# A change to a kernel

A Trainium2 kernel in raw Bass. Each change is traced through the code before it is run; then its result is given, and at the end why.

## The inputs

From the reference program:

~~~python
D_MODEL = 1024
BATCH = 1
SEQ = 256
DEPTH = 2
CONV_WIDTH = 512
CONV_HEADS = 8
CONV_HEAD_DIM = CONV_WIDTH // CONV_HEADS
CONV_K = 3
GMLP_WIDTH = 512
GMLP_HEADS = 4
GMLP_HEAD_DIM = GMLP_WIDTH // GMLP_HEADS
CHUNK = 128
MIX_WIDTH = CONV_WIDTH + GMLP_WIDTH
IN_PROJ_WIDTH = 3 * CONV_WIDTH + 2 * GMLP_WIDTH
D_FF_DENSE = 2816
N_EXPERTS = 8
TOP_K = 2
D_FF_EXPERT = 3584
N_DENSE = (DEPTH + 1) // 2
N_MOE = DEPTH // 2
ALPHA = (2 * DEPTH) ** 0.25
BETA = (8 * DEPTH) ** -0.25
LN_EPS = 1e-5
RMS_EPS = 1e-6
kernel_name = "hybrid_conv_sgu_moe_deepnorm"
_drawn_inputs = setup_inputs
def setup_inputs(seed: int = 0) -> dict:
    key = jax.random.key(seed)
    ks = jax.random.split(key, 24)
    n = jax.random.normal
    f32 = jnp.float32
    return {
        "x": n(ks[0], (BATCH, SEQ, D_MODEL), f32),
        "w_in": n(ks[1], (DEPTH, D_MODEL, IN_PROJ_WIDTH), f32) * D_MODEL ** -0.5,
        "conv_w": n(ks[2], (DEPTH, CONV_K, CONV_WIDTH), f32) * CONV_K ** -0.5,
        "v_g": 1.0 + 0.01 * n(ks[3], (DEPTH, GMLP_WIDTH), f32),
        "v_b": 0.01 * n(ks[4], (DEPTH, GMLP_WIDTH), f32),
        "w_s": n(ks[5], (DEPTH, GMLP_HEADS, CHUNK, CHUNK), f32) * CHUNK ** -0.5,
        "b_s": 1.0 + 0.01 * n(ks[6], (DEPTH, GMLP_HEADS, CHUNK), f32),
        "out_g": 1.0 + 0.01 * n(ks[7], (DEPTH, MIX_WIDTH), f32),
        "w_out": n(ks[8], (DEPTH, MIX_WIDTH, D_MODEL), f32) * (BETA * MIX_WIDTH ** -0.5),
        "ln1_g": 1.0 + 0.01 * n(ks[9], (DEPTH, D_MODEL), f32),
        "ln1_b": 0.01 * n(ks[10], (DEPTH, D_MODEL), f32),
        "ln2_g": 1.0 + 0.01 * n(ks[11], (DEPTH, D_MODEL), f32),
        "ln2_b": 0.01 * n(ks[12], (DEPTH, D_MODEL), f32),
        "w_gate": n(ks[13], (N_DENSE, D_MODEL, D_FF_DENSE), f32) * D_MODEL ** -0.5,
        "w_up": n(ks[14], (N_DENSE, D_MODEL, D_FF_DENSE), f32) * D_MODEL ** -0.5,
        "w_down": n(ks[15], (N_DENSE, D_FF_DENSE, D_MODEL), f32) * (BETA * D_FF_DENSE ** -0.5),
        "w_router": n(ks[16], (N_MOE, D_MODEL, N_EXPERTS), f32) * D_MODEL ** -0.5,
        "we_gate": n(ks[17], (N_MOE, N_EXPERTS, D_MODEL, D_FF_EXPERT), f32) * D_MODEL ** -0.5,
        "we_up": n(ks[18], (N_MOE, N_EXPERTS, D_MODEL, D_FF_EXPERT), f32) * D_MODEL ** -0.5,
        "we_down": n(ks[19], (N_MOE, N_EXPERTS, D_FF_EXPERT, D_MODEL), f32) * (BETA * D_FF_EXPERT ** -0.5),
    }
def setup_inputs(seed=0):
    import zlib
    import numpy as np
    out = dict(_drawn_inputs(seed))
    spreads = {}
    factors = {'v_g': 8.0,
     'v_b': 8.0,
     'b_s': 8.0,
     'out_g': 8.0,
     'ln1_g': 3.076,
     'ln1_b': 2.963,
     'ln2_g': 3.458,
     'ln2_b': 3.134}
    for name, (base, spread) in spreads.items():
        noise = np.random.default_rng([zlib.crc32(name.encode()), seed]).standard_normal(out[name].shape)
        drawn = base * np.exp(spread * noise) if base else spread * noise
        out[name] = __import__('jax').numpy.asarray(drawn.astype(out[name].dtype))
    for name, factor in factors.items():
        out[name] = (out[name] * factor).astype(out[name].dtype)
    return out
~~~

## The kernel

This version passes the check below. Parts that the changes do not touch are left out, as marked.

~~~python
import concourse.bass as bass
from concourse import mybir
from contextlib import ExitStack
P = 128
BANK = 512
DEPTH = 2
ALPHA = (2 * DEPTH) ** 0.25
LN_EPS = 1e-5
RMS_EPS = 1e-6
TOP_K = 2
def hybrid_trunk_kernel(nc, x_in, w_in, conv_w, v_g, v_b, w_s, b_s, out_g, w_out, ln1_g, ln1_b, ln2_g, ln2_b,
                        w_gate, w_up, w_down, w_router, we_gate, we_up, we_down, out):
# ... lines 13 to 18 left out
    ds = bass.ds
    _, TOK, D = x_in.shape
    NT = TOK // P
    KD = D // P
# ... lines 23 to 27 left out
    E = we_gate.shape[1]
    FF_D = w_gate.shape[2]
    FF_E = we_gate.shape[3]
# ... lines 31 to 35 left out
    COL = 512
    MIX = 2 * 5 + 4
    GROUPS = FF_D // HALF
    STEPS = FF_E // COL
    E_PIECES = 6 * STEPS
    DENSE_AT = MIX
    MIX1_AT = DENSE_AT + 3 * GROUPS
    MOE_AT = MIX1_AT + MIX
# ... lines 44 to 53 left out
    def step_down(s):
        return step_at(s + 1) + 4 if s < STEPS - 1 else E_PIECES - 2
    ctx = ExitStack()
    with ctx:
        def sb(name, shape, dt=f32):
            return ctx.enter_context(nc.sbuf_tensor(name, shape, dt))
        def sem(name):
            return ctx.enter_context(nc.semaphore(name))
# ... lines 62 to 69 left out
        hT_hi = sb("hT_hi", [P, 4 * TOK], f32r)
        hT_lo = sb("hT_lo", [P, 4 * TOK], f32r)
        pick = sb("pick", [P, NT, TOK], f32r)
        pickT = sb("pickT", [P, NT, TOK], f32r)
# ... lines 74 to 78 left out
        ident = sb("ident", [P, P])
        mean_conv = sb("mean_conv", [P, P])
        mean_gmlp = sb("mean_gmlp", [P, P])
        before = sb("before", [P, P])
# ... lines 83 to 108 left out
        xT_hi, xT_lo, y_hi, y_lo, xg_hi, xg_lo = (
            a[:, :].rearrange("p (k t) -> p k t", k=KD) for a in (t_hi, t_lo, a_hi, a_lo, a_hi, a_lo))
        x_hi, x_lo, ys_hi, ys_lo = (
# ... lines 112 to 123 left out
        combine = small[:, 112:128].rearrange("p (n e) -> p n e", n=NT)
# ... lines 125 to 135 left out
        LN_C = [O_G + DEPTH * KD * (1 + i) for i in range(4)]
# ... lines 137 to 139 left out
        def out_g_col(l, c):
            return chan[:, O_G + l * KD + c:O_G + l * KD + c + 1]
        def ln_col(which, l, k):
            i = LN_C[which] + l * KD + k
            return chan[:, i:i + 1]
        accp = ctx.enter_context(nc.psum_tensor("accp", [P, 4, BANK], f32))
        turn = ctx.enter_context(nc.psum_tensor("turn", [P, 4, BANK], f32))
        acc_half = accp[:, :, :].rearrange("p b (c s) -> p (b c) s", c=2)
        turn_half = turn[:, :, :].rearrange("p b (c s) -> p (b c) s", c=2)
        def tile_sum(n):
            return accp[:, 2 * n:2 * n + 2, :].rearrange("p b c -> p (b c)")
        slot_filled = [sem(f"slot_filled{i}") for i in range(RING)]
        low_affine = [sem(f"low_affine{n}") for n in range(NT)]
        high_affine = [sem(f"high_affine{n}") for n in range(NT)]
        x1_product, x1_affine = sem("x1_product"), sem("x1_affine")
        vrows_reloaded, ln_reloaded = sem("vrows_reloaded"), sem("ln_reloaded")
        hi_done, split_done, piece_used = sem("hi_done"), sem("split_done"), sem("piece_used")
        x_loaded, ws_loaded, chan_loaded, vrows_loaded, bs_loaded, ln_loaded, wr_loaded = (
            sem(n) for n in ("x_loaded", "ws_loaded", "chan_loaded", "vrows_loaded", "bs_loaded", "ln_loaded",
                             "wr_loaded"))
        ident_zero, ident_ready, consts_ready, before_ones, ws_masked, mean_conv_ready = (
            sem(n) for n in ("ident_zero", "ident_ready", "consts_ready", "before_ones", "ws_masked",
                             "mean_conv_ready"))
        x_transposed, ws_transposed, chan_transposed = sem("x_transposed"), sem("ws_transposed"), sem("chan_transposed")
        wsT_ready, chan_ready, xT_hi_ready, xT_ready = (
            sem(n) for n in ("wsT_ready", "chan_ready", "xT_hi_ready", "xT_ready"))
        z_done, v_gelu, v_var, v_rstd, v_ready, cg_ready, q_ready, zb_ready, y_conv_raw = (
            sem(n) for n in ("z_done", "v_gelu", "v_var", "v_rstd", "v_ready", "cg_ready", "q_ready", "zb_ready",
                             "y_conv_raw"))
        u_gelu, y_gmlp_raw, conv_squared, gmlp_squared = (
            sem(n) for n in ("u_gelu", "y_gmlp_raw", "conv_squared", "gmlp_squared"))
        conv_mean, gmlp_mean, rms_log, rms_ready, y_normed, y_hi_ready, y_ready = (
            sem(n) for n in ("conv_mean", "gmlp_mean", "rms_log", "rms_ready", "y_normed", "y_hi_ready", "y_ready"))
        sum_done, ln_var, ln_rstd, ln_coef, ln_norm, x_affine, affine_step = (
            sem(n) for n in ("sum_done", "ln_var", "ln_rstd", "ln_coef", "ln_norm", "x_affine", "affine_step"))
        silu_ready, h_whole, h_hi_ready, h_ready = (sem(n) for n in ("silu_ready", "h_whole", "h_hi_ready", "h_ready"))
# ... lines 176 to 183 stand in the diff
        out_ready, out_written, dve_step = sem("out_ready"), sem("out_written"), sem("dve_step")
        def upto(p, e=0):
# ... lines 186 to 191 stand in the diff
            def load(p, src, e=0):
                if p >= RING:
                    sp.wait_ge(split_done, upto(p - RING, e))
                dst = raw[:, p % RING, :].rearrange("p (k f) -> p k f", k=src.shape[1])
                sp.dma_start(dst, src).then_inc(slot_filled[p % RING], 16)
            def columns(w, c0):
                return w[:, c0:c0 + HALF].rearrange("(k p) f -> p k f", p=P)
            def rows(w, r0):
                return w[r0:r0 + HALF, :].rearrange("(j p) d -> p j d", p=P)
            def mixer(at, l, between):
                for i, c0 in enumerate((CW, 2 * CW, 3 * CW + GW, 0, 3 * CW)):
                    for half in range(2):
                        load(at + 2 * i + half, columns(w_in[l], c0 + half * HALF))
                    between(i)
                for i in range(4):
                    load(at + 10 + i, rows(w_out[l], i * HALF))
            def small_inputs(i):
                if i == 0:
                    sp.dma_start(ws_raw, w_s.rearrange("l h t s -> t (l h) s")).then_inc(ws_loaded, 16)
                if i == 1:
                    for j, a in enumerate((v_g, v_b)):
# ... lines 213 to 215 left out
                if i == 4:
                    for j, a in enumerate((ln1_g, ln1_b)):
# ... lines 218 to 227 left out
            with sp.Fori(0, E) as e:
                wg, wu, wd = (w[0, ds(e, 1)].rearrange("o (k p) f -> p (o k) f", p=P) for w in (we_gate, we_up, we_down))
                for s in range(STEPS + 1):
                    if s < STEPS:
                        for i, w in enumerate((wg, wu)):
                            for half in range(2):
                                load(MOE_AT + step_at(s) + 2 * i + half,
                                     w[:, half * KD // 2:(half + 1) * KD // 2, s * COL:(s + 1) * COL], e)
                    if s:
                        for half in range(2):
                            j0 = 4 * (s - 1) + 2 * half
                            load(MOE_AT + step_down(s - 1) + half, wd[:, j0:j0 + 2, :], e)
# ... lines 240 to 244 left out
        def _(pool):
            nc.gpsimd.memset(ident[:], 0.0).then_inc(ident_zero, 1)
# ... lines 247 to 268 left out
            def layer_norm(number, following):
# ... lines 270 to 272 left out
                for n in range(NT if number < 2 else 1):
                    pool.wait_ge(x_transposed, transposed(number + 1, n))
                    nc.gpsimd.tensor_tensor(x[:, n, :], x[:, n, :], ln_rows[:, 0, :],
                                            ALU.mult).then_inc(affine_step, 1)
                    pool.wait_ge(affine_step, NT * number + n + 1)
                    nc.gpsimd.tensor_tensor(x[:, n, :], x[:, n, :], ln_rows[:, 1, :], ALU.add).then_inc(x_affine, 1)
# ... lines 279 to 294 left out
            for n in range(NT):
                pool.wait_ge(x_lo_ready, n + 1)
                nc.gpsimd.tensor_scalar(x[:, n, :], x[:, n, :], ALPHA, None, ALU.mult).then_inc(acc_added, 1)
# ... lines 298 to 300 left out
        def _(act):
# ... lines 302 to 308 left out
            def split_hi(p, e=0):
                act.wait_ge(slot_filled[p % RING], e * (16 * TURNS) + 16 * (p // RING + 1))
                if p >= PARTS:
                    act.wait_ge(piece_used, upto(p - PARTS, e))
                nc.scalar.copy(w_hi[:, p % PARTS, :], raw[:, p % RING, :]).then_inc(hi_done, 1)
            def splits(first, last, e=0):
                for p in range(first, last + 1):
                    split_hi(p, e)
            def used(p, e=0):
                act.wait_ge(piece_used, upto(p, e))
            def round_xT(build, n, half, source):
                nc.scalar.copy(xT_hi[:, 4 * half:4 * half + 4, n * P:(n + 1) * P], source).then_inc(xT_hi_ready, 1)
# ... lines 321 to 334 left out
            def normalise(number):
                for n in range(NT):
                    act.wait_ge(ln_coef, NT * number + n + 1)
                    for half in range(2):
                        cols = slice(half * D // 2, (half + 1) * D // 2)
# ... lines 340 to 346 left out
            for l in range(DEPTH):
                at = l * MIX1_AT
                for i in range(2):
                    used(at + i)
                    nc.scalar.copy(cg[:, 2 * i:2 * i + 2, :],
                                   turn_half[:, 4 + 2 * i:6 + 2 * i, :]).then_inc(cg_ready, 1)
                    split_hi(at + 3 + i)
                splits(at + 5, at + 7)
                for n in range(NT):
                    used(at + 5)
                    nc.scalar.activation(v[:, n, :], accp[:, n, :], ACT.Gelu).then_inc(v_gelu, 1)
# ... lines 358 to 389 left out
                roots(1, gmlp_mean, turn_half[:, 4:8, :], zb2)
                round_y(1)
                splits(at + 13, at + 14)
                if l == 0:
# ... lines 394 to 396 left out
                    splits(at + 15, at + 16)
                    for j in range(GROUPS):
                        if 0 < j < GROUPS - 1:
                            split_hi(dense_gate(j + 1))
                        used(dense_up(j))
                        nc.scalar.activation(silu_buf[:, j % 2], turn_half[:, 4 * (j % 2):4 * (j % 2) + 2, :],
# ... lines 403 to 408 left out
                        nc.scalar.copy(h_hi[:, j % 2], h_buf[:, j % 2]).then_inc(h_hi_ready, 1)
# ... lines 410 to 413 left out
                    splits(MIX1_AT + 1, MIX1_AT + 2)
                else:
                    normalise(2)
                    transposed_hi(3, 0, 1)
                    splits(MOE_AT + 1, MOE_AT + 2)
            act.wait_ge(gap_ready, 1)
            nc.scalar.activation(exp_gap, gap, ACT.Exp).then_inc(gap_exp, 1)
            for n in range(NT):
                act.wait_ge(x1_affine if n else x_affine, 1 if n else NT * 2 + 1)
                nc.scalar.copy(x_hi[:, n, :], x[:, n, :]).then_inc(x_hi_ready, 1)
            act.wait_ge(counts_ready, 1)
            def expert(e, tiles):
                def split_e(first, last):
                    splits(MOE_AT + first, MOE_AT + last, e)
                def silu_step(s):
                    used(MOE_AT + step_at(s) + 1, e)
                    if tiles == 1:
                        nc.scalar.activation(silu_e[:, s % 2, :], turn[:, 2 * (s % 2), :],
                                             ACT.Silu).then_inc(e_silu, 1)
                    else:
                        nc.scalar.activation(silu_e, turn[:, 0:4:2, :], ACT.Silu).then_inc(e_silu, 1)
                def round_h(s):
                    act.wait_ge(e_hT, e * STEPS + (s + 1))
                    if tiles == 1:
                        nc.scalar.copy(hT_hi[:, (s % 2) * BANK:(s % 2 + 1) * BANK],
                                       accp[:, 2 + s % 2, :]).then_inc(e_hT_hi, 1)
# ... lines 440 to 452 stand in the diff
                for s in range(1, STEPS):
                    b = step_at(s)
                    split_e(b, b + 3)
                    silu_step(s)
                    if tiles == 1:
                        round_h(s - 1)
# ... lines 459 to 478 stand in the diff
            def step(ins):
                steps[0] += 1
                ins.then_inc(dve_step, 1)
                dve.wait_ge(dve_step, steps[0])
            def rest_of(out, whole, hi):
                return nc.vector.tensor_tensor(out, whole, hi.bitcast(f32), ALU.subtract)
            def split_lo(p, e=0):
                dve.wait_ge(hi_done, upto(p, e))
                rest_of(w_lo[:, p % PARTS, :], raw[:, p % RING, :], w_hi[:, p % PARTS, :]).then_inc(split_done, 1)
            def splits(first, last, e=0):
                for p in range(first, last + 1):
                    split_lo(p, e)
            def used(p, e=0):
                dve.wait_ge(piece_used, upto(p, e))
            def rest_of_xT(build, n, half, source):
                dve.wait_ge(xT_hi_ready, transposed(build, n, half))
                at = slice(n * P, (n + 1) * P)
                rest_of(xT_lo[:, 4 * half:4 * half + 4, at], source,
                        xT_hi[:, 4 * half:4 * half + 4, at]).then_inc(xT_ready, 1)
            def transposed_rest(build, which, l):
                for n in range(NT):
                    at = slice(n * P, (n + 1) * P)
                    for half in range(n, 2):
                        dve.wait_ge(x_transposed, transposed(build, n, half))
                        for k in range(4):
                            i = 4 * half + k
                            last = nc.vector.tensor_scalar(xT[:, i, at], turn[:, 2 * n + half, k * P:(k + 1) * P],
                                                           ln_col(which, l, i), ln_col(which + 1, l, i),
                                                           ALU.mult, ALU.add)
# ... lines 508 to 519 left out
            def coefficients(number, n):
                dve.wait_ge(ln_rstd, NT * number + n + 1)
                nc.vector.scalar_tensor_tensor(out=shift[:, n:n + 1], in0=mv[n][:, 0:1], scalar=-1.0,
                                               in1=rstd[:, 2 + n:3 + n], op0=ALU.mult, op1=ALU.mult).then_inc(ln_coef, 1)
            def layer_norm(number, last_piece):
                for n in range(NT):
                    if number:
                        dve.wait_ge(x_affine, NT * (number - 1) + n + 1)
                    for half in range(2):
# ... lines 529 to 532 left out
                        cols = slice(half * BANK, (half + 1) * BANK)
# ... lines 534 to 541 left out
            def choose(e):
# ... lines 543 to 545 left out
                last.then_inc(pick_ready, 1)
# ... lines 547 to 555 left out
            for l in range(DEPTH):
# ... lines 557 to 559 left out
                if l == 0:
                    dve.wait_ge(chan_transposed, 1)
                    nc.vector.tensor_copy(chan[:], accp[:, 1, 0:N_CHAN]).then_inc(chan_ready, 1)
# ... lines 563 to 565 left out
                for i in range(2):
# ... lines 567 to 569 left out
                    nc.vector.tensor_tensor(q[:, 2 * i:2 * i + 2, 2:], turn_half[:, 2 * i:2 * i + 2, :],
                                            cg[:, 2 * i:2 * i + 2, :], ALU.mult).then_inc(q_ready, 1)
# ... lines 572 to 578 left out
                for k in range(1, TAPS):
                    for c in range(CB):
                        last = nc.vector.scalar_tensor_tensor(out=conv[:, c, :], in0=q[:, c, k:k + TOK],
# ... lines 582 to 586 left out
                for n in range(NT):
# ... lines 588 to 593 left out
                    nc.vector.tensor_tensor(v[:, n, :], v[:, n, :], v_rows[:, 1, :], ALU.add).then_inc(v_ready, 1)
                    if n == 0:
                        split_lo(at + 8)
                for i in range(2):
                    used(at + 6 + i)
                    nc.vector.tensor_tensor(y[:, 2 * i:2 * i + 2, :], turn_half[:, 4 + 2 * i:6 + 2 * i, :],
                                            conv[:, 2 * i:2 * i + 2, :], ALU.mult).then_inc(y_conv_raw, 1)
                splits(at + 9, at + 11)
                def over_rms(group, buf):
                    c0 = CB * group
                    for i in range(2):
                        dve.wait_ge(rms_ready, 4 * l + 2 * group + i + 1)
                        for c in (2 * i, 2 * i + 1):
                            last = nc.vector.scalar_tensor_tensor(out=y[:, c0 + c, :], in0=y[:, c0 + c, :],
# ... lines 608 to 610 left out
                def rest_of_y(group):
                    c0 = CB * group
                    dve.wait_ge(y_hi_ready, 2 * l + group + 1)
                    rest_of(y_lo[:, c0:c0 + CB, :], y[:, c0:c0 + CB, :], y_hi[:, c0:c0 + CB, :]).then_inc(y_ready, 1)
# ... lines 615 to 618 left out
                for i in range(2):
                    for n in range(NT):
                        last = nc.vector.tensor_tensor(zb[:, 2 * i:2 * i + 2, n, :],
# ... lines 622 to 626 left out
                for i in range(2):
                    dve.wait_ge(u_gelu, 2 * l + i + 1)
                    nc.vector.tensor_tensor(y[:, CB + 2 * i:CB + 2 * i + 2, :], y[:, CB + 2 * i:CB + 2 * i + 2, :],
                                            zb2[:, 2 * i:2 * i + 2, :], ALU.mult).then_inc(y_gmlp_raw, 1)
# ... lines 631 to 635 left out
                if l == 0:
# ... lines 637 to 639 left out
                    for j in range(GROUPS):
# ... lines 641 to 643 left out
                        nc.vector.tensor_tensor(h_buf[:, j % 2], turn_half[:, 4 * (j % 2) + 2:4 * (j % 2) + 4, :],
                                                silu_buf[:, j % 2], ALU.mult).then_inc(h_whole, 1)
# ... lines 646 to 650 left out
                        rest_of(h_lo[:, j % 2], h_buf[:, j % 2], h_hi[:, j % 2]).then_inc(h_ready, 1)
# ... lines 652 to 656 left out
                else:
# ... lines 658 to 660 left out
                    nc.vector.tensor_tensor(x[:, 1, :], x[:, 1, :], ln_rows[:, 0, :], ALU.mult).then_inc(x1_product, 1)
                    dve.wait_ge(x1_product, 1)
                    nc.vector.tensor_tensor(x[:, 1, :], x[:, 1, :], ln_rows[:, 1, :], ALU.add).then_inc(x1_affine, 1)
# ... lines 664 to 666 left out
            step(nc.vector.tensor_copy(logits, accp[:, 0, 0:NT * E].rearrange("p (n e) -> p n e", n=NT)))
            for values, peak, chosen in ((logits, top, first_oh), (rest, top2, second_oh)):
                if values is rest:
                    step(nc.vector.scalar_tensor_tensor(out=rest, in0=first_oh, scalar=-3.0e38, in1=logits,
                                                        op0=ALU.mult, op1=ALU.add))
                step(nc.vector.tensor_reduce(peak, values, X, ALU.max))
                step(nc.vector.tensor_tensor(tmp_e, values, bcast(peak), ALU.is_equal))
                step(nc.vector.tensor_tensor(tmp_e, tmp_e, rank[:], ALU.mult))
                step(nc.vector.tensor_reduce(best, tmp_e, X, ALU.max))
                step(nc.vector.tensor_tensor(chosen, tmp_e, bcast(best), ALU.is_equal))
            nc.vector.tensor_tensor(mask, first_oh, second_oh, ALU.add).then_inc(mask_ready, 1)
            nc.vector.tensor_tensor(gap, top2, top, ALU.subtract).then_inc(gap_ready, 1)
            splits(MOE_AT + 1, MOE_AT + 2)
# ... lines 680 to 682 left out
            step(nc.vector.tensor_tensor(g_second, exp_gap, g_first, ALU.mult))
            nc.vector.tensor_tensor(combine, first_oh, bcast(g_first), ALU.mult)
            step(nc.vector.tensor_tensor(tmp_e, second_oh, bcast(g_second), ALU.mult))
            step(nc.vector.tensor_tensor(combine, combine, tmp_e, ALU.add))
            dve.wait_ge(pos_done, 1)
            nc.vector.tensor_copy(count_i[:], accp[0:1, 1, NT * E:(NT + 1) * E]).then_inc(counts_ready, 1)
            nc.vector.memset(slot_of[:, :, E:E + 1], -1000.0)
            step(nc.vector.scalar_tensor_tensor(out=slot_of[:, :, 0:E],
                                                in0=accp[:, 1, 0:NT * E].rearrange("p (n e) -> p n e", n=NT),
                                                scalar=1000.0, in1=mask, op0=ALU.add, op1=ALU.mult))
            step(nc.vector.tensor_scalar_add(slot_of[:, :, 0:E], slot_of[:, :, 0:E], -1000.0))
            choose(0)
            for n in range(NT):
                dve.wait_ge(x_hi_ready, n + 1)
                rest_of(x_lo[:, n, :], x[:, n, :], x_hi[:, n, :]).then_inc(x_lo_ready, 1)
            dve.wait_ge(counts_ready, 1)
            def expert(e, tiles):
                def split_e(first, last):
                    splits(MOE_AT + first, MOE_AT + last, e)
                def times_up(s):
                    dve.wait_ge(e_silu, e * STEPS + (s + 1))
                    used(MOE_AT + step_at(s) + 3, e)
                    if tiles == 1:
                        nc.vector.tensor_tensor(h_e[:, s % 2, :], turn[:, 2 * (s % 2) + 1, :], silu_e[:, s % 2, :],
                                                ALU.mult).then_inc(e_h, 1)
                    else:
                        nc.vector.tensor_tensor(h_e, turn[:, 1:4:2, :], silu_e, ALU.mult).then_inc(e_h, 1)
                def rest_of_h(s):
                    dve.wait_ge(e_hT_hi, e * STEPS + (s + 1))
                    if tiles == 1:
                        at = slice((s % 2) * BANK, (s % 2 + 1) * BANK)
                        rest_of(hT_lo[:, at], accp[:, 2 + s % 2, :], hT_hi[:, at]).then_inc(e_hT_lo, 1)
# ... lines 715 to 723 stand in the diff
                    rest_of_h(0)
                for s in range(1, STEPS):
                    b = step_at(s)
                    if tiles == 1:
                        if s == 1:
                            split_e(b, b + 1)
                            times_up(0)
                            split_e(b + 2, b + 3)
                        else:
                            times_up(s - 1)
                            split_e(b, b + 3)
                        rest_of_h(s - 1)
                    else:
                        split_e(b, b + 3)
                    if s == 1:
                        choose(e + 1)
                    split_e(b + 4, b + 5)
                    if tiles == 2:
                        times_up(s)
# ... lines 743 to 768 stand in the diff
                dve.wait_ge(ln_rstd, NT * 3 + n + 1)
                step(nc.vector.tensor_scalar(x[:, n, :], x[:, n, :], mv[n][:, 0:1], rstd[:, 2 + n:3 + n],
                                             ALU.subtract, ALU.mult))
                step(nc.vector.tensor_tensor(x[:, n, :], x[:, n, :], ln_rows[:, 0, :], ALU.mult))
                nc.vector.tensor_tensor(x[:, n, :], x[:, n, :], ln_rows[:, 1, :], ALU.add).then_inc(out_ready, 1)
        @block.tensor
        def _(pe):
            def split(p, e=0):
                pe.wait_ge(split_done, upto(p, e))
                return w_hi[:, p % PARTS, :], w_lo[:, p % PARTS, :]
            def split_columns(p):
                return [a.rearrange("p (k f) -> p k f", k=KD) for a in split(p)]
            def split_rows(p, e=0):
                return [a.rearrange("p (j d) -> p j d", j=2) for a in split(p, e)]
            def product(to, left, right, start, stop, **group):
                (lh, ll), (rh, rl) = left, right
                nc.tensor.matmul(to, lh, rh, start=start, stop=False, **group)
                nc.tensor.matmul(to, lh, rl, start=False, stop=False, **group)
                return nc.tensor.matmul(to, ll, rh, start=False, stop=stop, **group)
            def transpose_x(build):
                for n in range(NT):
                    for half in range(2):
                        if build:
                            pe.wait_ge(ln_norm, transposed(build - 1, n, half))
                        for k in range(4):
                            cols = slice((4 * half + k) * P, (4 * half + k + 1) * P)
                            last = nc.tensor.transpose(turn[:, 2 * n + half, k * P:(k + 1) * P], x[:, n, cols],
                                                       ident[:])
                        last.then_inc(x_transposed, 1)
            def two_blocks(p, to, build=None):
                wh, wl = split_columns(p)
                for b in range(2):
                    at = slice(b * P, (b + 1) * P)
                    for k in range(KD):
                        if build is not None and b == 0 and k in (0, KD // 2):
                            pe.wait_ge(xT_ready, transposed(build, NT - 1, 2 * k // KD))
                        last = product(to[:, b, :], (wh[:, k, at], wl[:, k, at]), (xT_hi[:, k, :], xT_lo[:, k, :]),
                                       k == 0, k == KD - 1)
                last.then_inc(piece_used, 1)
            def two_rows(p, left, first, last_one, between=None):
                wd = split_rows(p)
                for n in range(NT):
                    for half in range(2):
                        for j in range(2):
                            cols = slice(half * BANK, (half + 1) * BANK)
                            last = product(accp[:, 2 * n + half, :], [a[:, j, n * P:(n + 1) * P] for a in left],
                                           [a[:, j, cols] for a in wd], first and j == 0, last_one and j == 1)
# ... lines 816 to 819 left out
                last.then_inc(piece_used, 1)
# ... lines 821 to 823 left out
            for l in range(DEPTH):
# ... lines 825 to 827 left out
                if l == 0:
                    pe.wait_ge(chan_loaded, 16 * 6)
                    nc.tensor.transpose(accp[:, 1, 0:N_CHAN], chan_rows[:],
                                        ident[0:N_CHAN, 0:N_CHAN]).then_inc(chan_transposed, 1)
# ... lines 832 to 840 left out
                for half in range(2):
# ... lines 842 to 847 left out
                    last.then_inc(piece_used, 1)
# ... lines 849 to 856 left out
                for b in range(2):
                    pe.wait_ge(conv_squared, 2 * l + b + 1)
                    nc.tensor.matmul(accp[:, b, :], mean_conv[:], conv_sq[:, 2 * b:2 * b + 2, :].rearrange(
# ... lines 860 to 863 left out
                for h in range(HEADS):
                    for n in range(NT):
                        last = nc.tensor.matmul(acc_half[:, CB + h, n * P:(n + 1) * P], v[:, n, h * P:(h + 1) * P],
                                                wsT[:, l * HEADS + h, :], start=True, stop=True)
                last.then_inc(z_done, 1)
                two_blocks(at + 9, turn_half[:, 2:4, :])
                def gmlp_means():
                    for b in range(2):
                        pe.wait_ge(gmlp_squared, 2 * l + b + 1)
                        nc.tensor.matmul(turn[:, 2 + b, :], mean_gmlp[:], gmlp_sq[:, 2 * b:2 * b + 2, :].rearrange(
# ... lines 874 to 883 left out
                for j in range(GROUPS + 1):
                    if j < GROUPS:
                        for i, p in enumerate((dense_gate(j), dense_up(j))):
                            two_blocks(p, turn_half[:, 4 * (j % 2) + 2 * i:4 * (j % 2) + 2 * i + 2, :],
# ... lines 888 to 893 left out
            pe.wait_ge(wr_loaded, 16)
            for n in range(NT):
                pe.wait_ge(low_affine[n], 3)
                pe.wait_ge(high_affine[n], 3)
                for k in range(KD):
                    last = nc.tensor.matmul(accp[:, 0, n * E:(n + 1) * E], xT[:, k, n * P:(n + 1) * P], wr[:, k, :],
                                            start=(k == 0), stop=(k == KD - 1))
            last.then_inc(logits_done, 1)
            pe.wait_ge(mask_ready, 1)
            nc.tensor.matmul(accp[:, 1, 0:E], before[:], mask[:, 0, :], start=True, stop=True)
            nc.tensor.matmul(accp[:, 1, E:2 * E], before[:], mask[:, 1, :], start=True, stop=False)
            nc.tensor.matmul(accp[:, 1, E:2 * E], ones[:], mask[:, 0, :], start=False, stop=True)
            nc.tensor.matmul(accp[:, 1, 2 * E:3 * E], ones[:], mask[:, 0, :], start=True, stop=False)
# ... lines 907 to 919 stand in the diff
                        to = accp[:, 2 + s % 2, :] if tiles == 1 else turn[:, 2 * o, :]
                        src = h_e[:, s % 2 if tiles == 1 else o, :]
                        for b in range(COL // P):
                            last = nc.tensor.transpose(to[:, b * P:(b + 1) * P], src[:, b * P:(b + 1) * P], ident[:])
                    last.then_inc(e_hT, 1)
# ... lines 925 to 940 stand in the diff
                        w = [a.rearrange("p (k f) -> p k f", k=KD // 2) for a in split(p, e)]
                        for o in range(tiles):
                            to = turn[:, 2 * (s % 2 if tiles == 1 else o) + which, :]
                            for kk in range(KD // 2):
                                k = half * (KD // 2) + kk
# ... lines 946 to 991 stand in the diff
                    expert(e, 2)
                with pe.Else():
                    expert(e, 1)
_INS = ["x", "w_in", "conv_w", "v_g", "v_b", "w_s", "b_s", "out_g", "w_out", "ln1_g", "ln1_b", "ln2_g", "ln2_b",
        "w_gate", "w_up", "w_down", "w_router", "we_gate", "we_up", "we_down"]
def kernel(**inputs):
    import numpy as np
    import concourse.bacc as bacc
    from concourse.bass_utils import run_bass_kernel_spmd
    nc = bacc.Bacc("TRN2", target_bir_lowering=False, num_devices=1)
    arrays, args = {}, []
    for name in _INS:
        a = np.ascontiguousarray(inputs[name])
# ... lines 1005 to 1011 left out
~~~

## The check

Each version is built for the chip and then run in the instruction-level simulator with its race detector on. The run must end, and the outputs must be finite and agree with the reference within bounds. A version can fail by a data race, a semaphore race, a deadlock, NaN or inf, wrong values, a read of memory that it has not written, or a refusal by the build. The simulator fills memory that was never written with NaN and refuses most reads of bytes that still belong to an earlier tile. The race detector takes semaphore waits and drains, with what follows from them, as order. Queue order serves between TensorE's matmuls and transposes, except in the row-tile case below; on another engine it does not order a compute instruction's write after an earlier compute instruction's read, whatever the distance. It also counts as data races, when nothing orders them, two engines on one PSUM bank and 32-partition quadrant, reads included; two matmuls from different row tiles of one tiling mode into one bank and quadrant; and two Pool instructions in which different Q7 cores both read or both write the same 16 partitions, the cores being counted from each operand's start partition. A wait on an engine's compute instruction covers its earlier compute instructions. Most reads of SBUF or PSUM bytes last written under another tensor's name are refused, padding included.

## Change 1, to the kernel above

~~~diff
--- before.py
+++ after.py
@@ -176,8 +176,9 @@
         logits_done, gap_ready, gap_exp, mask_ready, pos_done, counts_ready, pick_ready, x_hi_ready, x_lo_ready = (
             sem(n) for n in ("logits_done", "gap_ready", "gap_exp", "mask_ready", "pos_done", "counts_ready",
                              "pick_ready", "x_hi_ready", "x_lo_ready"))
-        gathered, xg_hi_ready, xg_lo_ready, pick_transposed, pickT_ready = (
-            sem(n) for n in ("gathered", "xg_hi_ready", "xg_lo_ready", "pick_transposed", "pickT_ready"))
+        gathered, xg_hi_ready, xg_lo_ready, half_summed = (
+            sem(n) for n in ("gathered", "xg_hi_ready", "xg_lo_ready", "half_summed"))
+        slots_written, slots_read = sem("slots_written"), sem("slots_read")
         e_silu, e_h, e_hT, e_hT_hi, e_hT_lo, ys_hi_ready, ys_ready, scattered, acc_added = (
             sem(n) for n in ("e_silu", "e_h", "e_hT", "e_hT_hi", "e_hT_lo", "ys_hi_ready", "ys_ready", "scattered",
                              "acc_added"))
@@ -186,6 +187,17 @@
             return e * E_PIECES + (p + 1)
         def transposed(build, n, half=1):
             return 2 * (NT * build + n) + half + 1
+        def added(e):
+            return e * (2 * NT) + NT
+        def out_half(hi, lo, tiles, half):
+            if tiles == 2:
+                return [a[:, :, half * BANK:(half + 1) * BANK] for a in (ys_hi, ys_lo)]
+            at = (1 - half) * BANK
+            return [a[:, at:at + BANK].unsqueeze(1) for a in (hi, lo)]
+        def acc_half_tile(banks):
+            return accp[:, banks:banks + 2, :].rearrange("p b (k t) -> p (b k) t", t=P)
+        def first_slots(banks):
+            return turn[:, banks:banks + 2, :].rearrange("p b (k t) -> p (b k) t", t=P)
         block = ctx.enter_context(nc.Block())
         @block.sync
         def _(sp):
@@ -440,13 +452,18 @@
                     else:
                         nc.scalar.copy(hT_hi[:, :].rearrange("p (o f) -> p o f", o=2),
                                        turn[:, 0:4:2, :]).then_inc(e_hT_hi, 1)
-                act.wait_ge(gathered, e * 2 + 1)
-                nc.scalar.copy(xg_hi[:, :, 0:tiles * P], (turn_half if tiles == 2 else turn[:, 0:2, :].rearrange(
-                    "p b (k t) -> p (b k) t", t=P))).then_inc(xg_hi_ready, 1)
-                act.wait_ge(pick_transposed, e + 1)
-                nc.scalar.copy(pickT[:, 0:tiles, :], accp[:, 2, 0:tiles * TOK].rearrange(
-                    "p (o t) -> p o t", o=tiles)).then_inc(pickT_ready, 1)
+                if tiles == 2:
+                    act.wait_ge(slots_written, e * 2 + 1)
+                    nc.scalar.copy(xg_hi[:, :, P:], acc_half_tile(0))
+                    nc.scalar.copy(xg_lo[:, :, P:], acc_half_tile(2)).then_inc(slots_read, 1)
+                    act.wait_ge(slots_written, e * 2 + 2)
+                    nc.scalar.copy(pickT[:], accp[:, 2, :].rearrange("p (o t) -> p o t", o=2)).then_inc(slots_read, 1)
                 split_e(3, 3)
+                if tiles == 1:
+                    for n in range(NT):
+                        act.wait_ge(slots_written, e * 2 + n + 1)
+                        nc.scalar.copy(pickT[:, 0, n * P:(n + 1) * P],
+                                       accp[:, 2 + n, 0:P]).then_inc(slots_read, 1)
                 silu_step(0)
                 if tiles == 2:
                     round_h(0)
@@ -459,20 +476,34 @@
                     split_e(b + 4, b + 5)
                     if tiles == 2:
                         round_h(s)
-                split_e(E_PIECES - 2, E_PIECES - 1)
+                split_e(E_PIECES - 2, E_PIECES - 2)
                 if tiles == 1:
                     round_h(STEPS - 1)
-                used(MOE_AT + E_PIECES - 1, e)
-                nc.scalar.copy(ys_hi[:, 0:tiles, :], accp[:, 0:2 * tiles, :].rearrange(
-                    "p (o b) c -> p o (b c)", o=tiles)).then_inc(ys_hi_ready, 1)
+                split_e(E_PIECES - 1, E_PIECES - 1)
+                with act.If(e < E - 1):
+                    split_e(E_PIECES, E_PIECES + 1)
+                for half in range(2):
+                    if half == 0:
+                        act.wait_ge(half_summed, e + 1)
+                    else:
+                        used(MOE_AT + E_PIECES - 1, e)
+                    nc.scalar.copy(out_half(hT_hi, hT_lo, tiles, half)[0],
+                                   accp[:, half:2 * tiles:2, :]).then_inc(ys_hi_ready, 1)
+                if tiles == 2:
+                    act.wait_ge(scattered, e * 2 + 2)
+                first_tokens(e + 1)
+                with act.If(e < E - 1):
+                    split_e(E_PIECES + 2, E_PIECES + 2)
+            def first_tokens(e):
+                act.wait_ge(gathered, e * 2 + 1)
+                nc.scalar.copy(xg_hi[:, :, 0:P], first_slots(0)).then_inc(xg_hi_ready, 1)
+            first_tokens(0)
             with act.Fori(0, E) as e:
                 many = act.value_load(count_i[0:1, ds(e, 1)], min_val=0, max_val=TOK)
                 with act.If(many > P):
                     expert(e, 2)
                 with act.Else():
                     expert(e, 1)
-                with act.If(e < E - 1):
-                    splits(MOE_AT + E_PIECES, MOE_AT + E_PIECES + 2, e)
         @block.vector
         def _(dve):
             steps = [0]
@@ -715,9 +746,6 @@
                     else:
                         lo, hi = (a[:, :].rearrange("p (o f) -> p o f", o=2) for a in (hT_lo, hT_hi))
                         rest_of(lo, turn[:, 0:4:2, :], hi).then_inc(e_hT_lo, 1)
-                dve.wait_ge(gathered, e * 2 + 2)
-                nc.vector.tensor_copy(xg_lo[:, :, 0:tiles * P], (acc_half if tiles == 2 else turn[:, 2:4, :].rearrange(
-                    "p b (k t) -> p (b k) t", t=P))).then_inc(xg_lo_ready, 1)
                 split_e(3, 3)
                 if tiles == 2:
                     times_up(0)
@@ -743,26 +771,40 @@
                         rest_of_h(s)
                 if tiles == 1:
                     times_up(STEPS - 1)
-                split_e(E_PIECES - 2, E_PIECES - 1)
+                split_e(E_PIECES - 2, E_PIECES - 2)
                 if tiles == 1:
                     rest_of_h(STEPS - 1)
-                dve.wait_ge(ys_hi_ready, e + 1)
-                rest_of(ys_lo[:, 0:tiles, :], accp[:, 0:2 * tiles, :].rearrange("p (o b) c -> p o (b c)", o=tiles),
-                        ys_hi[:, 0:tiles, :]).then_inc(ys_ready, 1)
+                split_e(E_PIECES - 1, E_PIECES - 1)
+                with dve.If(e < E - 1):
+                    split_e(E_PIECES, E_PIECES + 1)
+                for half in range(2):
+                    dve.wait_ge(ys_hi_ready, e * 2 + half + 1)
+                    hi, lo = out_half(hT_hi, hT_lo, tiles, half)
+                    rest_of(lo, accp[:, half:2 * tiles:2, :], hi).then_inc(ys_ready, 1)
+                if tiles == 2:
+                    dve.wait_ge(scattered, e * 2 + 2)
+                first_tokens(e + 1)
+                with dve.If(e < E - 1):
+                    split_e(E_PIECES + 2, E_PIECES + 2)
+            def first_tokens(e):
+                dve.wait_ge(gathered, e * 2 + 2)
+                nc.vector.tensor_copy(xg_lo[:, :, 0:P], first_slots(2)).then_inc(xg_lo_ready, 1)
+            first_tokens(0)
             with dve.Fori(0, E) as e:
                 many = dve.value_load(count_i[0:1, ds(e, 1)], min_val=0, max_val=TOK)
                 with dve.If(many > P):
                     expert(e, 2)
                 with dve.Else():
                     expert(e, 1)
-                with dve.If(e < E - 1):
-                    splits(MOE_AT + E_PIECES, MOE_AT + E_PIECES + 2, e)
-                dve.wait_ge(acc_added, e * NT + NT)
-                for n in range(NT):
-                    dve.wait_ge(scattered, e * NT + n + 1)
-                    nc.vector.scalar_tensor_tensor(out=x[:, n, :], in0=tile_sum(n), scalar=combine[:, n, ds(e, 1)],
-                                                   in1=x[:, n, :], op0=ALU.mult, op1=ALU.add).then_inc(acc_added, 1)
-            dve.wait_ge(acc_added, NT * (E + 1))
+                dve.wait_ge(acc_added, added(e))
+                for half in range(2):
+                    dve.wait_ge(scattered, e * 2 + half + 1)
+                    cols = slice(half * BANK, (half + 1) * BANK)
+                    for n in range(NT):
+                        nc.vector.scalar_tensor_tensor(out=x[:, n, cols], in0=accp[:, 2 * n + half, :],
+                                                       scalar=combine[:, n, ds(e, 1)], in1=x[:, n, cols],
+                                                       op0=ALU.mult, op1=ALU.add).then_inc(acc_added, 1)
+            dve.wait_ge(acc_added, added(E))
             dve.wait_ge(ln_reloaded, 32 * 3)
             for n in range(NT):
                 statistics(x[:, n, :], n, 2 + n, D, LN_EPS, ln_var)
@@ -907,13 +949,24 @@
             nc.tensor.matmul(accp[:, 1, 2 * E:3 * E], ones[:], mask[:, 1, :], start=False, stop=True).then_inc(pos_done, 1)
             pe.wait_ge(counts_ready, 1)
             pe.wait_ge(x_lo_ready, NT)
+            def gather(e, part, to, first_slot):
+                for k in range(KD):
+                    for n in range(NT):
+                        last = nc.tensor.matmul(to[:, k, :], part[:, n, k * P:(k + 1) * P],
+                                                pick[:, n, first_slot:first_slot + P], start=(n == 0), stop=(n == NT - 1))
+                return last
+            def gather_first(e):
+                pe.wait_ge(pick_ready, e + 1)
+                gather(e, x_hi, first_slots(0), 0).then_inc(gathered, 1)
+                gather(e, x_lo, first_slots(2), 0).then_inc(gathered, 1)
             def expert(e, tiles):
-                def gather(part, to):
-                    for k in range(KD):
-                        for n in range(NT):
-                            last = nc.tensor.matmul(to[:, k, :], part[:, n, k * P:(k + 1) * P], pick[:, n, 0:tiles * P],
-                                                    start=(n == 0), stop=(n == NT - 1))
-                    last.then_inc(gathered, 1)
+                def transpose_pick():
+                    for n in range(NT):
+                        for o in range(tiles):
+                            to = accp[:, 2 + n, 0:P] if tiles == 1 else accp[:, 2, o * TOK + n * P:o * TOK + (n + 1) * P]
+                            last = nc.tensor.transpose(to, pick[:, n, o * P:(o + 1) * P].bitcast(f32), ident[:])
+                        if tiles == 1 or n == NT - 1:
+                            last.then_inc(slots_written, 1)
                 def transpose_h(s):
                     pe.wait_ge(e_h, e * STEPS + (s + 1))
                     for o in range(tiles):
@@ -925,16 +978,31 @@
                 def down(s):
                     pe.wait_ge(e_hT_lo, e * STEPS + (s + 1))
                     for half in range(2):
-                        wd = split_rows(MOE_AT + step_down(s) + half, e)
+                        p = MOE_AT + step_down(s) + half
+                        if s == STEPS - 1 and half:
+                            down_last(p)
+                            continue
+                        wd = split_rows(p, e)
                         for j in range(2):
-                            b = 2 * half + j
                             for o in range(tiles):
-                                at = (s % 2 if tiles == 1 else o) * BANK + b * P
                                 for c in range(2):
-                                    last = product(accp[:, 2 * o + c, :], [a[:, at:at + P] for a in (hT_hi, hT_lo)],
-                                                   [a[:, j, c * BANK:(c + 1) * BANK] for a in wd],
-                                                   s == 0 and b == 0, s == STEPS - 1 and b == 3)
+                                    last = down_product(s, half, wd, j, o, c)
                         last.then_inc(piece_used, 1)
+                        if tiles == 1 and s == STEPS - 2 and half == 0:
+                            transpose_h(STEPS - 1)
+                def down_product(s, half, wd, j, o, c):
+                    b = 2 * half + j
+                    at = (s % 2 if tiles == 1 else o) * BANK + b * P
+                    return product(accp[:, 2 * o + c, :], [a[:, at:at + P] for a in (hT_hi, hT_lo)],
+                                   [a[:, j, c * BANK:(c + 1) * BANK] for a in wd],
+                                   s == 0 and b == 0, s == STEPS - 1 and b == 3)
+                def down_last(p):
+                    wd = split_rows(p, e)
+                    for c in range(2):
+                        for j in range(2):
+                            for o in range(tiles):
+                                last = down_product(STEPS - 1, 1, wd, j, o, c)
+                        last.then_inc(piece_used if c else half_summed, 1)
                 def half_step(s, which):
                     for half in range(2):
                         p = MOE_AT + step_at(s) + 2 * which + half
@@ -946,46 +1014,41 @@
                                 last = product(to, [a[:, k, o * P:(o + 1) * P] for a in (xg_hi, xg_lo)],
                                                [a[:, kk, :] for a in w], k == 0, k == KD - 1)
                         last.then_inc(piece_used, 1)
-                pe.wait_ge(pick_ready, e + 1)
-                if tiles == 1:
-                    gather(x_hi, turn[:, 0:2, :].rearrange("p b (k t) -> p (b k) t", t=P))
-                    gather(x_lo, turn[:, 2:4, :].rearrange("p b (k t) -> p (b k) t", t=P))
-                    pe.wait_ge(acc_added, e * NT + NT)
-                else:
-                    gather(x_hi, turn_half)
-                    pe.wait_ge(acc_added, e * NT + NT)
-                    gather(x_lo, acc_half)
-                    pe.wait_ge(xg_lo_ready, e + 1)
-                for o in range(tiles):
-                    for n in range(NT):
-                        last = nc.tensor.transpose(accp[:, 2, o * TOK + n * P:o * TOK + (n + 1) * P],
-                                                   pick[:, n, o * P:(o + 1) * P].bitcast(f32), ident[:])
-                last.then_inc(pick_transposed, 1)
                 pe.wait_ge(xg_hi_ready, e + 1)
                 pe.wait_ge(xg_lo_ready, e + 1)
-                pe.wait_ge(pickT_ready, e + 1)
+                if tiles == 2:
+                    pe.wait_ge(acc_added, added(e))
+                    gather(e, x_hi, acc_half_tile(0), P)
+                    gather(e, x_lo, acc_half_tile(2), P).then_inc(slots_written, 1)
+                    pe.wait_ge(slots_read, e * 2 + 1)
+                    transpose_pick()
                 for s in range(STEPS):
                     half_step(s, 0)
+                    if s == 0 and tiles == 1:
+                        pe.wait_ge(acc_added, added(e))
+                        transpose_pick()
                     if s and tiles == 1:
                         transpose_h(s - 1)
                     half_step(s, 1)
+                    if s == 0:
+                        pe.wait_ge(slots_read, e * 2 + 2)
                     if s:
                         down(s - 1)
                     if tiles == 2:
                         transpose_h(s)
                         pe.wait_ge(e_hT_lo, e * STEPS + (s + 1))
-                if tiles == 1:
-                    transpose_h(STEPS - 1)
                 down(STEPS - 1)
-                pe.wait_ge(ys_ready, e + 1)
-                for n in range(NT):
-                    for half in range(2):
+                gather_first(e + 1)
+                for half in range(2):
+                    pe.wait_ge(ys_ready, e * 2 + half + 1)
+                    for n in range(NT):
                         for o in range(tiles):
-                            for i, part in enumerate((ys_hi, ys_lo)):
+                            for i, part in enumerate(out_half(hT_hi, hT_lo, tiles, half)):
                                 last = nc.tensor.matmul(accp[:, 2 * n + half, :], pickT[:, o, n * P:(n + 1) * P],
-                                                        part[:, o, half * BANK:(half + 1) * BANK],
-                                                        start=(o == 0 and i == 0), stop=(o == tiles - 1 and i == 1))
+                                                        part[:, o, :], start=(o == 0 and i == 0),
+                                                        stop=(o == tiles - 1 and i == 1))
                     last.then_inc(scattered, 1)
+            gather_first(0)
             with pe.Fori(0, E) as e:
                 many = pe.value_load(count_i[0:1, ds(e, 1)], min_val=0, max_val=TOK)
                 with pe.If(many > P):
~~~

### Trace

**1. Hunks in order.**
- Semaphores: `pick_transposed` and `pickT_ready` go; `half_summed`, `slots_written` and `slots_read` come.
- Helpers: `added(e)` = 4e+2; `out_half` places the one-tile result in `hT_hi`/`hT_lo`; `acc_half_tile` and `first_slots` view two banks as [P, 8, 128].
- ACT expert head: copies second-slot tokens and `pickT` out of `accp`.
- ACT tail: the splits are reordered, `ys` is copied by halves, and `first_tokens(e+1)` reads `turn` banks 0-1.
- DVE head: the gather copy is removed.
- DVE tail: `rest_of` by halves, `first_tokens` reads `turn` banks 2-3, and the accumulation runs per half.
- PE: `gather`, `gather_first` and `transpose_pick` are added.
- PE `down`: `down_last` is added, and `transpose_h(STEPS-1)` moves inside `down(STEPS-2)`.
- PE expert body: the order changes, and the scatter runs per half.

**2. Counts.** STEPS = 3584/512 = 7, E = 8, NT = 2.
- `gathered`: 2 before the loop and 2 per expert. The last waits are 8·2+1 = 17 and 18, and the total is 18.
- `pick_ready`: `choose(0)` plus one `choose(e+1)` per expert gives 9, and `gather_first(8)` waits for 9. `slot_of` column E is memset, so `choose(8)` has data.
- `slots_written`, `slots_read`, `ys_hi_ready`, `ys_ready` and `scattered` each rise by 2 per expert in both branches.
- `acc_added`: Pool gives 2 and DVE 4 per expert, which matches `added(e)`; the final wait is 34.
- `piece_used`: `down_last` still gives one for piece 41.

All counts agree.

**3. Can the moved `transpose_h(6)` or the earlier splits deadlock?** From the ACT loop (`split_e(3,3)`, then six pieces per step), step 1 starts at 4 and step 6 at 34. `step_down(5)` is 38 and `step_down(6)` is 40. The prologue splits `MOE_AT+1..+2` before any expert piece is used, which fits PARTS = 3; the definition is left out.
- One tile: after piece 38, PE waits for `e_h` of step 6. DVE issues `times_up(6)` after `split_e(38,39)`. ACT's split of 39 needs piece 36 used, which precedes piece 38. `silu_step(6)` comes earlier still. No cycle.
- ACT: split 40 needs 37 used; `round_h(6)` follows; split 41 needs 38; splits 42 and 43 need 39 and 40. PE uses 40 after `e_hT_lo`, which DVE gives before its split 41.
- Split 44 needs 41 used, and ACT has already waited for that.

The chain runs through.

**4. One-tile `hT` reuse for the result.** Step 6 keeps its `hT` at offset (6%2)·512 = 0. Half 0 is written at `at = (1 - half) * BANK` = 512, the step 5 slot. Its readers in `down(5)` precede `half_summed`, which ACT waits for. Half 1 goes to offset 0 after `used(MOE_AT + E_PIECES - 1, e)`. The next expert's `round_h(0)` overwrites offset 0 after `e_hT`, a PE instruction later than the scatter. Ordered.

**5. PSUM banks at the tail.** With `half_summed` passed, ACT reads `accp[:, 0:2*tiles:2]` (bank 0, or banks 0 and 2) while `down_last` with c = 1 writes banks 1 and 3: disjoint. DVE reads the same banks after `ys_hi_ready`.
- Scatter half 0 writes banks 0 and 2 after `ys_ready` 2e+1. In the one-tile case bank 2 last held `hT` of step 6, read before that on both engines.
- Scatter half 1 writes banks 1 and 3 after `ys_ready` 2e+2. DVE accumulates from banks 0 and 2 only after `scattered` 2e+1.

No two engines meet on a bank here.

**6. `gather_first(e+1)` into `turn`.** One tile: the last readers are `silu_step(6)` and `times_up(6)`, both behind `e_h`, which PE waits for in `transpose_h(6)`. Two tiles: `rest_of_h(6)` is waited for through `e_hT_lo`. ACT then reads banks 0-1 and DVE banks 2-3, and the next `half_step` waits for both `xg_hi_ready` and `xg_lo_ready`. Each 128-column group closes before the next `start=True` in the bank, so no open sum loses its bits.

**7. `xg` against `ys`.** The guard `if tiles == 2: wait scattered, e*2+2` puts the `xg` write after the scatter's read of `ys`, whatever storage `ys` has (those lines are cut). With one tile `ys` is not touched. The `xg` readers, the `half_step` products, precede `gathered`. ACT's writes to `xg[:, :, P:]` wait for `slots_written`, later than the previous scatter and behind `xg_lo_ready`.

**8. `pick` overwritten by `choose(e+1)`.** Its inner lines are left out. By the printed lines: in the one-tile case, `times_up(0)` waits `used(3)`, a PE instruction after `transpose_pick`. In the two-tile case `times_up(0)` likewise follows. `choose` comes after both. `pickT` is rewritten after `slots_written`, which is later than the previous scatter.

**9. One-tile `transpose_pick`.** It waits `acc_added` for `added(e)` and then writes banks 2 and 3. ACT reads bank 2 after the first increment while PE writes bank 3. `transpose_h(0)` writes bank 2 after `slots_read` 2e+2. `down(0)` into banks 0-1 follows the `acc_added` wait. Closed.

**10. Two-tile head.** ACT copies banks 0-3 after `slots_written` 2e+1; the increment on the second copy covers the first. PE waits `slots_read` 2e+1 before `transpose_pick` writes bank 2 and before `half_step(0,0)` reads `xg`. `down(0)` writes bank 2 after `slots_read` 2e+2. Does `slots_written` race? Its second increment sits behind `slots_read` 2e+1, which ACT gives after its first wait, so it is ordered.

**11. Same-engine neighbours on DVE.** The four accumulations write distinct `x[:, n, cols]` blocks. The previous expert's writes are covered by `dve.wait_ge(acc_added, added(e))`. DVE's `first_tokens` writes `xg_lo[:, :, 0:P]`; in the two-tile case DVE's earlier `ys_lo` write is covered by `ys_ready`, then `scattered`, which DVE waits for.

**12. Expert 0.** `gather_first(0)` writes `turn` after `x_lo_ready`, which DVE gives after `transposed_rest`. ACT's last `turn` reads precede its `x_hi` copies, which DVE waited for. The two-tile gather writes `accp` bank 1 after `added(0)` = 2, from Pool through `x_lo_ready`, after DVE's `slot_of` read. The first `xg` write follows `gathered`, long after the `y` readers on PE.

**13. Values and build.** Gathered sums select single f32r values, so a ScalarE copy into `xg_lo` keeps them. With two tiles the `out_half` shape is [P, 2, 512], matching `accp[:, half:4:2, :]`; with one tile it is [P, 1, 512]. `start` and `stop` in `down_last` still mark b = 0 and b = 3 per bank. An `If(e < E - 1)` now nests inside the `many` branch; the Trainium skill does not say whether that costs anything at build. After expert 7 the extra `first_tokens(8)` writes `xg`, unread, while later printed code does not touch `xg`.

**14. Forecast.** No printed line leaves a fault open. The riskiest new access is ACT's copy of half 0 into `hT_hi[:, 512:1024]` while `down_last` still runs. It is closed by `act.wait_ge(half_summed, e + 1)` and by `down_last` reading only offset 0 and writing bank 1. Remaining risk lies in the nested conditionals and the cut definitions. The version is expected to pass.

Verdict before the run: it passes the check (chance of passing: 77 in 100).

### Result

The version passed the check.

## Why change 1 passed

A near version failed with a data race:

~~~text
PsumBankConflict: PSUM bank conflict (core 0): Activation READ(accp) and the earlier PE WRITE(accp) both use PSUM bank 2, partitions 0-31, and nothing orders them: the earlier instruction is PE instruction #2648 and engine Activation is only synchronized with PE instructions through #2647.
Prior Instruction I-6868 :  PE Matmult out=[dt.float32@accp_set+1152:[[2048, 128], [1, 128]]] in=[dt.float32@ident_set:[[128, 128], [1, 128]], dt.float32@pick_set+256:[[512, 128], [1, 128]]] start_tensor_calc=True stop_tensor_calc=True is_transpose=True tile_size=(128, 128) tile_position=(0, 0)  update:S[slots_written]++1
[cut]
~~~

From that version to this one:

~~~diff
--- before.py
+++ after.py
@@ -464,5 +464,5 @@
                         act.wait_ge(slots_written, e * 2 + n + 1)
                         nc.scalar.copy(pickT[:, 0, n * P:(n + 1) * P],
-                                       accp[:, 2, n * P:(n + 1) * P]).then_inc(slots_read, 1)
+                                       accp[:, 2 + n, 0:P]).then_inc(slots_read, 1)
                 silu_step(0)
                 if tiles == 2:
@@ -964,6 +964,6 @@
                     for n in range(NT):
                         for o in range(tiles):
-                            last = nc.tensor.transpose(accp[:, 2, o * TOK + n * P:o * TOK + (n + 1) * P],
-                                                       pick[:, n, o * P:(o + 1) * P].bitcast(f32), ident[:])
+                            to = accp[:, 2 + n, 0:P] if tiles == 1 else accp[:, 2, o * TOK + n * P:o * TOK + (n + 1) * P]
+                            last = nc.tensor.transpose(to, pick[:, n, o * P:(o + 1) * P].bitcast(f32), ident[:])
                         if tiles == 1 or n == NT - 1:
                             last.then_inc(slots_written, 1)
~~~

The tightest new place is the one-tile `transpose_pick`, where PE gives `slots_written` after each n. ACT's first copy waits only for `e * 2 + 1`, which covers the n = 0 transpose and not the n = 1 transpose.

In the near version both transposes went to `accp[:, 2, ...]`, columns 0-127 and 128-255. The message's PE write is `accp_set+1152` = 2·512 + 128, the n = 1 transpose; its input `pick_set+256` is `pick[:, 1, 0:P]`. ACT was synchronized through #2647, and that write is #2648. The ACT read is cut from the message; it is the n = 0 copy of columns 0-127, since the n = 1 copy waits for `e * 2 + 2`, the increment that this write carries.

The bytes are disjoint, but the bank and quadrant are shared. The message reports that sharing. The rule is stated in the Trainium skill, "PSUM — Partial Sum Buffer": two engines on one bank and 32-partition quadrant collide even at different addresses, and colliding reads mostly return wrong data. On a chip this was not run.

The passing line `to = accp[:, 2 + n, 0:P] if tiles == 1` sends n = 1 to bank 3, and ACT reads `accp[:, 2 + n, 0:P]`. The two-tile branch keeps bank 2, protected by `if tiles == 1 or n == NT - 1`: one increment after all four transposes.

The trace in hindsight. Step 9 decided it: "ACT reads bank 2 after the first increment while PE writes bank 3", the very separation the near version lacked. One clause of step 13 is misplaced: `down_last` runs only b = 2 and b = 3 and never sets `start`, which `down_product` sets at `s == 0 and b == 0` in `down(0)`; the conclusion of the step stands.

Step 3 rested on an inferred PARTS = 3 and inferred `step_at` values; steps 7 and 8 touched left-out lines (storage of `ys`, the inner lines of `choose`); step 13 left the nested `If(e < E - 1)` open. The result settles that the nesting builds and that the simulator run met no deadlock or race at those places on the branches it took. Which branch, one tile or two, each expert took in the passing run is not shown.

To carry over. When one semaphore increment after a group of matmuls or transposes is split into one increment per instruction, check that the PSUM bank the reader opens after the first increment is not the bank and quadrant that the next TensorE write targets; disjoint columns do not separate them.
